# A change to a kernel

A Trainium2 kernel in raw Bass. Each change is traced through the code before it is run; then its result is given, and at the end why.

## The inputs

From the reference program:

~~~python
D_MODEL = 1024
BATCH = 1
SEQ = 256
DEPTH = 2
DEC_BATCH = 8
DEC_SEQ = 8
PAST_LEN = 2048
PAGE_SIZE = 128
D_MIX = 2 * D_MODEL
HG_WIDTH = D_MIX // 2
HG_KDIM = 128
HG_HEADS = HG_WIDTH // HG_KDIM
HG_VDIM = HG_WIDTH // HG_HEADS
HG_CHUNK = 32
LB_FLOOR = 1e-30
M_DINNER = D_MIX - HG_WIDTH
M_HEADDIM = 64
M_HEADS = M_DINNER // M_HEADDIM
M_DSTATE = 128
M_GROUPS = 2
CONV_W = 4
CONV_DIM = M_DINNER + 2 * M_GROUPS * M_DSTATE
M_CHUNK = 64
DT_MIN = 0.001
DT_MAX = 0.1
D_FF = 2816
EPS = 1e-6
PROJ_SIZES = (HG_HEADS * HG_KDIM, HG_HEADS * HG_KDIM, HG_HEADS * HG_VDIM, HG_HEADS * HG_VDIM, M_DINNER, CONV_DIM, M_HEADS)
D_PROJ = sum(PROJ_SIZES)
PROJ_SPLITS = tuple(int(s) for s in np.cumsum(PROJ_SIZES)[:-1])
kernel_name = "hymba_hgrn2_mamba2_macaron_step"
_drawn_inputs = setup_inputs
def setup_inputs(seed: int = 0) -> dict:
    key = jax.random.key(seed)
    ks = jax.random.split(key, 24)
    f32 = jnp.float32
    def nrm(k, shape, fan):
        return jax.random.normal(k, shape, f32) * (fan ** -0.5)
    def gauss(k, shape, s=1.0):
        return jax.random.normal(k, shape, f32) * s
    dt = jnp.exp(jax.random.uniform(ks[9], (DEPTH, M_HEADS), f32) * (math.log(DT_MAX) - math.log(DT_MIN)) + math.log(DT_MIN))
    return {
        "x_prompt": gauss(ks[0], (BATCH, SEQ, D_MODEL)),
        "x_sample": gauss(ks[1], (DEC_BATCH, DEC_SEQ, D_MODEL)),
        "state_hgrn": gauss(ks[2], (DEPTH, DEC_BATCH, HG_HEADS, HG_KDIM, HG_VDIM), 0.5),
        "state_ssm": gauss(ks[3], (DEPTH, DEC_BATCH, M_HEADS, M_HEADDIM, M_DSTATE), 0.5),
        "state_conv": gauss(ks[4], (DEPTH, DEC_BATCH, CONV_W - 1, CONV_DIM)),
        "w_in": nrm(ks[5], (DEPTH, D_MODEL, D_PROJ), D_MODEL),
        "hg_lb_logits": gauss(ks[6], (DEPTH, HG_HEADS * HG_KDIM)),
        "conv_w": nrm(ks[7], (DEPTH, CONV_W, CONV_DIM), CONV_W),
        "conv_b": gauss(ks[8], (DEPTH, CONV_DIM), 0.02),
        "dt_bias": dt + jnp.log(-jnp.expm1(-dt)),
        "a_log": jnp.log(jax.random.uniform(ks[10], (DEPTH, M_HEADS), f32, minval=1.0, maxval=16.0)),
        "d_skip": 1.0 + gauss(ks[11], (DEPTH, M_HEADS), 0.1),
        "hg_norm_w": 1.0 + gauss(ks[12], (DEPTH, HG_WIDTH), 0.05),
        "ssm_norm_w": 1.0 + gauss(ks[13], (DEPTH, M_DINNER), 0.05),
        "w_out": nrm(ks[14], (DEPTH, D_MIX, D_MODEL), D_MIX),
        "ffn1_w_gate": nrm(ks[15], (DEPTH, D_MODEL, D_FF), D_MODEL),
        "ffn1_w_up": nrm(ks[16], (DEPTH, D_MODEL, D_FF), D_MODEL),
        "ffn1_w_down": nrm(ks[17], (DEPTH, D_FF, D_MODEL), D_FF),
        "ffn2_w_gate": nrm(ks[18], (DEPTH, D_MODEL, D_FF), D_MODEL),
        "ffn2_w_up": nrm(ks[19], (DEPTH, D_MODEL, D_FF), D_MODEL),
        "ffn2_w_down": nrm(ks[20], (DEPTH, D_FF, D_MODEL), D_FF),
        "norm_gain": 1.0 + gauss(ks[21], (DEPTH, 6, D_MODEL), 0.05),
    }
def setup_inputs(seed=0):
    import zlib
    import numpy as np
    out = dict(_drawn_inputs(seed))
    spreads = {}
    factors = {}
    for name, (base, spread) in spreads.items():
        noise = np.random.default_rng([zlib.crc32(name.encode()), seed]).standard_normal(out[name].shape)
        drawn = base * np.exp(spread * noise) if base else spread * noise
        out[name] = __import__('jax').numpy.asarray(drawn.astype(out[name].dtype))
    for name, factor in factors.items():
        out[name] = (out[name] * factor).astype(out[name].dtype)
    return out
~~~

## The kernel

This version passes the check below. Parts that the changes do not touch are left out, as marked.

~~~python
from contextlib import ExitStack
import concourse.bass as bass
from concourse import mybir
F32 = mybir.dt.float32
F32R = mybir.dt.float32r
I32 = mybir.dt.int32
U8 = mybir.dt.uint8
ACT = mybir.ActivationFunctionType
ALU = mybir.AluOpType
ds = bass.ds
P = 128
LAYERS = 2
D = 1024
DT_ = D // P
SEQ = 256
NB, SL = 8, 8
NS = NB * SL
T = SEQ + NS
FF = 2816
FT = FF // P
KD = 128
HH_ = 8
HG = 4
MH, HD = 16, 64
PAIRS = MH // 2
CT = 12
CW = 4
PADP = CW - 1 + SEQ
PADS = CW - 1 + SL
XBW = PADP + NB * PADS
# ... lines 31 to 35 left out
QSCALE = KD ** -0.5
UNIT = 2048
# ... lines 38 to 48 left out
C_GAIN, C_HGN, C_SSN, C_CB, C_CW, C_LBF, C_OML, C_DSK, C_DTB, C_A, C_END = (
# ... lines 50 to 54 left out
ROWS = ((slice(0, 128), slice(0, 2)), (slice(0, 64), slice(2, 3)))
class Signal:
    def __init__(self, ctx, nc, name, per_layer, before=0):
        self.sem = ctx.enter_context(nc.semaphore(name))
        self.per_layer, self.before = per_layer, before
    def after(self, l, n):
        return l * self.per_layer + (n + self.before)
# ... lines 62 to 64 left out
def build(nc, a, o, ctx):
    base = (nc.sbuf_base + 31) // 32 * 32
    top = nc.sbuf_usable_end
    def place(name, shape, dtype, at):
        size = 4 if dtype in (F32, F32R, I32) else 1
        n = size
        for s in shape[1:]:
            n *= s
        assert at + n <= top, (name, at + n, top)
        return nc.alloc_sbuf_tensor_at(name, shape, dtype, offset=at), (at + n + 31) // 32 * 32
    at = base
    X, at = place("X", [P, DT_, T], F32, at)
    at_xh = at
    XH, at = place("XH", [P, DT_, T], F32R, at)
    at_xl = at
    XL, at = place("XL", [P, DT_, T], F32R, at)
    at_hh = at
    HH, at = place("HH", [P, FT, T], F32R, at)
    at_hl = at
    HL, at = place("HL", [P, FT, T], F32R, at)
    RAW, at = place("RAW", [P, 2, UNIT], F32, at)
    WH, at = place("WH", [P, 2, UNIT], F32R, at)
    WL, at = place("WL", [P, 2, UNIT], F32R, at)
    IDENT, at = place("IDENT", [P, P], F32, at)
    ONES, at = place("ONES", [P, P], F32, at)
    TRI, at = place("TRI", [P, P], F32, at)
    USTR, at = place("USTR", [P, P], F32, at)
# ... lines 92 to 98 stand in the diff
    PAR, at = place("PAR", [P, C_END], F32, at)
    EPST, at = place("EPST", [P, 1], F32, at)
    FREE, at = place("FREE", [P, 1], F32, at)
    FREEV, at = place("FREEV", [P, 1], F32, at)
    ROOT, at = place("ROOT", [P, T], F32, at)
    RINV, at = place("RINV", [P, T], F32, at)
    WDT, at = place("WDT", [P, DT_, MH], F32, at)
    DTT, at = place("DTT", [P, 3, MH], F32, at)
    DTW, at = place("DTW", [P, 5, 3, MH], F32, at)
    AT, at = place("AT", [P, 3, MH], F32, at)
    REM, at = place("REM", [P, 4, MH], F32, at)
    CUMS, at = place("CUMS", [P, 3, MH], F32, at)
    arena = at
    XROW, e = place("XROW", [P, 3, D], F32, arena)
    PROWA, e = place("PROWA", [NROW_A, LAYERS, P], F32, e)
    PROWB, e = place("PROWB", [48, LAYERS, P], F32, e)
# ... lines 115 to 120 left out
    IBK, e = place("IBK", [NS, NB], I32, e)
    FB, e = place("FB", [NS, 2, NB], F32, e)
    LBW, e = place("LBW", [P, 8, 8], F32, e)
    YROW = XROW
    MS, e = place("MS", [P, DT_, T], F32, arena)
    SQ, e = place("SQ", [P, DT_, T], F32, e)
    SG, e = place("SG", [P, 2, 2, T], F32, e)
    HF, e = place("HF", [P, 2, 2, T], F32, e)
    SR, e = place("SR", [P, 2, 2, T], F32, e)
    XN = MS
    PRE0, e = place("PRE0", [P, HG, T], F32, arena)
    KF0, e = place("KF0", [P, HG, T], F32, e)
    QF0, e = place("QF0", [P, HG, T], F32, e)
    GO0, e = place("GO0", [P, HG, T], F32, e)
    PRE1, _ = place("PRE1", [P, HG, T], F32, at_hh + 8 * T * 4)
    KF1, _ = place("KF1", [P, HG, T], F32, at_hh + 12 * T * 4)
# ... lines 137 to 142 stand in the diff
    SQO, _ = place("SQO", [P, HG, T], F32, at_w)
    RTO, _ = place("RTO", [P, T], F32, at_w + HG * T * 4)
    VF0, e = place("VF0", [P, HG, T], F32, e)
    PROJ = ((PRE0, KF0, QF0, VF0, GO0), (PRE1, KF1, QF1, VF1, GO1))
    APR, e = place("APR", [P, 2, HG, P], F32, e)
# ... lines 148 to 154 stand in the diff
    S1, e0 = place("S1", [P, HG, KD], F32, e0)
    S2, e1 = place("S2", [P, HG, KD], F32, e1)
    assert e0 <= at_hl and e1 <= at_hl + FT * T * 4
    at_xb = arena
    XB, e = place("XB", [P, CT, XBW], F32, arena)
    at_acc = e
    ACC, e = place("ACC", [P, 2, 4, XBW], F32, e)
    XC, e = place("XC", [P, CT, T], F32, e)
    Z, _ = place("Z", [P, PAIRS, T], F32, at_hl + 8 * T * 4)
    at_dtx = e
    DTX, e = place("DTX", [P, 3, MH * HD], F32, e)
    BTOK, e = place("BTOK", [P, 3, 2 * P], F32, e)
    GM, em = place("GM", [P, 3, 2, P], F32, at_hh + tail + NB * KD * 4)
    assert em <= at_hl
    CROW, ec = place("CROW", [NB * 3 * 4, CT * P // 4], F32, at_hh + tail + (NB + HG) * KD * 4)
    assert ec <= at_hl
    CS, e2 = place("CS", [P, CT, 27], F32, at_acc)
    SIN2, e6 = place("SIN2", [P, NB, KD], F32, at_acc)
# ... lines 173 to 175 left out
    HSIN2 = [place(f"HSIN2{g}", [P, NB, KD], F32, at_hh + (4, 12)[g] * T * 4)[0] for g in range(2)]
    HSIN = [(SIN0, SIN1, s) for s in HSIN2]
    CO, _ = place("CO", [27, CT * P], F32, at_hh + 8 * T * 4)
# ... lines 179 to 182 left out
    STS, e4 = place("STS", [NS, 2, 2, NS], F32, e4)
# ... lines 184 to 187 left out
    HTS, e5 = place("HTS", [P, NB, P], F32, at_xl)
    BMK, e5 = place("BMK", [NS, NB // 2, P], F32, e5)
    CUMT, e5 = place("CUMT", [32 + MH, T], F32, e5)
    assert e5 <= at_hh
    SQS, _ = place("SQS", [P, PAIRS, T], F32, at_xb)
    PS = ctx.enter_context(nc.psum_tensor("PS", [P, 8, 512], F32))
# ... lines 194 to 197 left out
    def sig(name, per_layer=0, before=0):
        return Signal(ctx, nc, name, per_layer, before)
    consts_done = sig("consts_done")
# ... lines 201 to 208 left out
    const_step = sig("const_step")
# ... lines 210 to 237 left out
    w_ready = sig("w_ready", 2 * 16)
    tree_ready = sig("tree_ready", 2 * 14)
    score_ready = sig("score_ready", 2 * 8)
    picked = sig("picked", 2 * 8)
    vturn_ready = sig("vturn_ready", 2 * 3)
    vtok_ready = sig("vtok_ready", 2 * 3)
    kturn_ready = sig("kturn_ready", 2 * 3)
    ktok_ready = sig("ktok_ready", 2 * 3)
    sp1_ready = sig("sp1_ready", 2)
    s1_ready = sig("s1_ready", 2)
    sp2_ready = sig("sp2_ready", 2)
    s2_ready = sig("s2_ready", 2)
    s2_stored = sig("s2_stored", 2 * 16, 16)
    hs_in = tuple(sig(f"hs_in{s}", 2 * 16 * n) for s, n in enumerate(SLOT_HEADS))
    hs_stored = tuple(sig(f"hs_stored{s}", 2 * 16 * n, 16) for s, n in enumerate(SLOT_HEADS))
    vm_ready = sig("vm_ready", HH_)
# ... lines 254 to 259 stand in the diff
    oroot_ready = sig("oroot_ready", 2)
    orinv_ready = sig("orinv_ready", 2)
    obc_ready = sig("obc_ready", 4)
    gor_ready = sig("gor_ready", 4)
    ohg_ready = sig("ohg_ready", HH_, 1)
    ohh_ready = sig("ohh_ready", 2)
    ohl_ready = sig("ohl_ready", 2, 1)
    wdt_in = sig("wdt_in", 16)
    dtp_ready = sig("dtp_ready", 1)
    dt_step = sig("dt_step", 20)
    dt_exp = sig("dt_exp", 4)
    remp_ready = sig("remp_ready", 1)
    rem_ready = sig("rem_ready", 3)
    cum_ready = sig("cum_ready", 4)
    crow_in = sig("crow_in", 16)
    cturn_ready = sig("cturn_ready", 1)
    zeros_ready = sig("zeros_ready", 1)
# ... lines 277 to 279 left out
    acc_ready = sig("acc_ready", CT)
# ... lines 281 to 329 left out
    def _(sp):
        sp.dma_start(XROW[:, 0:2, :], a["x_prompt"][0].rearrange("(n p) d -> p n d", p=P)).then_inc(x_rows_in.sem, 16)
        sp.dma_start(XROW[0:NS, 2, :], a["x_sample"].rearrange("b t d -> (b t) d")).then_inc(x_rows_in.sem, 16)
        with nc.allow_non_contiguous_dma("small parameter rows"):
            r = 0
            for name, n in (("norm_gain", 48), ("hg_norm_w", 8), ("ssm_norm_w", 8), ("conv_b", 12),
                            ("hg_lb_logits", 8)):
                src = a[name]
                if name == "norm_gain":
                    src = src.rearrange("l g d -> l (g d)")
                sp.dma_start(PROWA[r:r + n, :, :], src.rearrange("l (r p) -> r l p", p=P)).then_inc(params_in.sem, 16)
                r += n
            sp.dma_start(PROWB[:, :, :], a["conv_w"].rearrange("l j (c p) -> (j c) l p", p=P)).then_inc(params_in.sem, 16)
            for hh in range(2):
                for l in range(LAYERS):
                    src = a["d_skip"].rearrange("l (i h) -> h l i", h=2)[hh:hh + 1, l, :]
                    sp.dma_start(PALL[64 * hh:64 * hh + 64, l, C_DSK:C_DSK + PAIRS],
                                 src.broadcast_to([64, PAIRS])).then_inc(params_in.sem, 16)
            for name, c in (("dt_bias", C_DTB), ("a_log", C_A)):
                src = a[name].rearrange("(o l) h -> o l h", o=1)
                sp.dma_start(PALL[:, :, c:c + MH], src.broadcast_to([P, LAYERS, MH])).then_inc(params_in.sem, 16)
        def fetch_columns(l, w, u, c0):
            slot, n, _ = u
            sp.wait_ge(lo_ready.sem, lo_ready.after(l, n) + (1 - 2))
            src = w[ds(l, 1), :, ds(c0, 256)].rearrange("o (k p) c -> p (o k) c", p=P)
            sp.dma_start(RAW[:, slot, :].rearrange("p (k c) -> p k c", c=256), src).then_inc(raw_landed[slot].sem, 16)
        def fetch_rows(l, w, u, r0):
            slot, n, _ = u
            sp.wait_ge(lo_ready.sem, lo_ready.after(l, n) + (1 - 2))
            src = w[ds(l, 1), ds(r0, 256), :].rearrange("o (k p) c -> p (o k) c", p=P)
            sp.dma_start(RAW[:, slot, :].rearrange("p (k c) -> p k c", c=D), src).then_inc(raw_landed[slot].sem, 16)
# ... lines 361 to 399 left out
            for i in range(PAIRS):
                ssm_states_out(l, i)
                if i + 3 < PAIRS:
                    ssm_state_in(l, i + 3)
            for i in range(2):
                fetch_rows(l, a["w_out"], unit(U_OUT + 4, i), i * 512 + 1024)
                fetch_rows(l, a["w_out"], unit(U_OUT + 5, i), i * 512 + 1280)
            ffn(l, U_UP2, U_DOWN2, "ffn2_w_gate", "ffn2_w_up", "ffn2_w_down")
        for n in range(3):
            sp.wait_ge(yout_ready.sem, n + 1)
            dst = (o["y_prompt"][0][n * P:(n + 1) * P, :] if n < 2 else o["y_sample"].rearrange("b t d -> (b t) d"))
            sp.dma_start(dst, YROW[0:TILES[n][1], n, :]).then_inc(y_stored.sem, 16)
        sp.wait_ge(y_stored.sem, 48)
    @block.gpsimd
    def _(pool):
        nc.gpsimd.iota(IT[:], pattern=[[1, P]], base=0, channel_multiplier=0).then_inc(iota_done.sem, 1)
# ... lines 416 to 429 stand in the diff
            nc.gpsimd.memset(ASM[:], 0.0).then_inc(hgz_ready.sem, 1)
            for h in range(HG):
                pool.wait_ge(vtok_ready.sem, vtok_ready.after(l, g * 3 + 2))
                if h:
                    pool.wait_ge(upd_ready.sem, upd_ready.after(l, g * 4 + h))
                if g == 1 and h == 0:
# ... lines 436 to 444 stand in the diff
                    PROJ[g][0][:, h, SEQ + SL - 1:T:SL].rearrange("p (b o) -> p b o", o=1).broadcast_to([P, NB, KD]),
                    ALU.mult).then_inc(decayed.sem, 1)
        def blocked_keys(g):
            nc.gpsimd.tensor_tensor(
                BMK[:], BTOK[0:NS, 2, g * P:(g + 1) * P].rearrange("p (o v) -> p o v", o=1).broadcast_to([NS, NB // 2, P]),
                BLK4[:].rearrange("p (b o) -> p b o", o=1).broadcast_to([NS, NB // 2, P]), ALU.mult).then_inc(bmk_ready.sem, 1)
        def mamba(l):
            pool.wait_ge(xc_ready.sem, xc_ready.after(l, 6))
            nc.gpsimd.tensor_tensor(CS[:, :, 0:3], XB[:, :, SEQ:PADP],
                                    ONES[:, 0:1].rearrange("p (a b) -> p a b", a=1).broadcast_to([P, CT, 3]),
                                    ALU.mult).then_inc(cs_ready.sem, 1)
            nc.gpsimd.tensor_copy(
                CS[:, :, 3:27].rearrange("p c (b j) -> p c b j", j=3),
                XB[:, :, PADP:].rearrange("p c (b j) -> p c b j", j=PADS)[:, :, :, SL:]).then_inc(cs_ready.sem, 1)
            pool.wait_ge(rem_ready.sem, rem_ready.after(l, 3))
            pool.wait_ge(cs_ready.sem, cs_ready.after(l, 2))
            for j, n in enumerate(TURNS):
                tn = TILES[n][1]
                pool.wait_ge(dtx_ready.sem, dtx_ready.after(l, j + 1))
                nc.gpsimd.tensor_tensor(
                    WX[0:tn, n, :].rearrange("p (h d) -> p h d", d=HD),
                    DTX[0:tn, n, :].rearrange("p (h d) -> p h d", d=HD),
                    REM[0:tn, n, :].rearrange("p (h o) -> p h o", o=1).broadcast_to([tn, MH, HD]),
                    ALU.mult).then_inc(wx_ready.sem, 1)
            nc.gpsimd.tensor_tensor(
                WXB[:].rearrange("p (h d) -> p h d", d=HD), DTX[:, 0, :].rearrange("p (h d) -> p h d", d=HD),
                REM[:, 3, :].rearrange("p (h o) -> p h o", o=1).broadcast_to([P, MH, HD]), ALU.mult).then_inc(wx_ready.sem, 1)
            pool.wait_ge(btok_ready.sem, btok_ready.after(l, 3))
            blocked_keys(0)
            for i in range(PAIRS):
# ... lines 475 to 477 left out
                nc.gpsimd.tensor_tensor(
                    s[:], s[:],
                    EC[:, i % 2, SEQ + SL - 1:T:SL].rearrange("p (b o) -> p b o", o=1).broadcast_to([P, NB, P]),
# ... lines 481 to 484 left out
        def ffn(l, f):
            def pair(j, par):
                pool.wait_ge(sg_ready.sem, sg_ready.after(l, j) + 1)
                nc.gpsimd.tensor_tensor(SR[:, par], SG[:, par],
                                        RINV[:].rearrange("p (o t) -> p o t", o=1).broadcast_to([P, 2, T]),
# ... lines 490 to 501 left out
    def _(act):
# ... lines 503 to 511 left out
        act.wait_ge(consts_done.sem, 1)
# ... lines 513 to 572 left out
        def hgrn_state_in(l, g, h):
            s = h % 3
            act.wait_ge(hs_stored[s].sem, hs_stored[s].after(l, 16 * (g * SLOT_HEADS[s] + h // 3)))
            act.dma_start(HSIN[g][s][:],
                          a["state_hgrn"][ds(l, 1), :, ds(g * 4 + h, 1)].rearrange("o b h k v -> k (o b h) v")
                          ).then_inc(hs_in[s].sem, 16)
        def projected(l, g, c):
# ... lines 580 to 584 left out
            h = slice(2 * (c % 2), 2 * (c % 2) + 2)
# ... lines 586 to 595 left out
        def conv_input(l, j):
# ... lines 597 to 601 left out
            copy(XB[:, 2 * j:2 * j + 2, CW - 1:PADP], PS[:, 6:8, 0:SEQ]).then_inc(xb_ready.sem, 1)
            copy(XB[:, 2 * j:2 * j + 2, PADP:].rearrange("p c (b j) -> p c b j", j=PADS)[:, :, :, CW - 1:],
                 PS[:, 6:8, SEQ:T].rearrange("p c (b j) -> p c b j", j=SL)).then_inc(xb_ready.sem, 1)
        def values(l, g):
            for j, n in enumerate(TURNS):
                tn = TILES[n][1]
                act.wait_ge(vturn_ready.sem, vturn_ready.after(l, g * 3 + j + 1))
                copy(VTOK[0:tn, n, :], PS[0:tn, 4 + j % 2, :]).then_inc(vtok_ready.sem, 1)
# ... lines 610 to 618 left out
        def conv_silu(l, q):
            act.wait_ge(tap_ready.sem, tap_ready.after(l, 12 * q + 12))
            nc.scalar.activation(XC[:, 4 * q:4 * q + 4, 0:SEQ], ACC[:, q % 2, :, 0:SEQ], ACT.Silu).then_inc(xc_ready.sem, 1)
            nc.scalar.activation(
                XC[:, 4 * q:4 * q + 4, SEQ:].rearrange("p c (b j) -> p c b j", j=SL),
                ACC[:, q % 2, :, PADP:].rearrange("p c (b j) -> p c b j", j=PADS)[:, :, :, 0:SL], ACT.Silu).then_inc(xc_ready.sem, 1)
# ... lines 625 to 630 left out
        def hgrn(l, g):
            def beside(place):
                for j in BESIDE[g][place]:
                    projected(l, 1, j) if g == 0 else conv_input(l, j)
# ... lines 635 to 639 left out
            for i in range(1, 8):
                beside(i)
            if g == 1:
                act.wait_ge(cturn_ready.sem, cturn_ready.after(l, 1))
                for c in range(3):
                    copy(XB[:, c::3, PADP:].rearrange("p q (b j) -> p q b j", j=PADS)[:, :, :, 0:CW - 1],
                         PS[:, 5, c * 96:(c + 1) * 96].rearrange("p (b j q) -> p q b j", b=NB, q=4)).then_inc(pads_ready.sem, 1)
            for j, n in enumerate(TURNS):
                tn = TILES[n][1]
                act.wait_ge(kturn_ready.sem, kturn_ready.after(l, g * 3 + j + 1))
                copy(KTOK[0:tn, n, :], PS[0:tn, j % 2, :]).then_inc(ktok_ready.sem, 1)
            if g == 1:
                hgrn_state_in(l, 1, 2)
            act.wait_ge(sp1_ready.sem, sp1_ready.after(l, g + 1))
            copy(S1[:], PS[:, 4, :].rearrange("p (h v) -> p h v", v=KD)).then_inc(s1_ready.sem, 1)
            act.wait_ge(s2_ready.sem, s2_ready.after(l, g + 1))
# ... lines 656 to 664 stand in the diff
                act.dma_start(o["hgrn_sample"][ds(l, 1), :, ds(g * 4 + h, 1)].rearrange("o b h k v -> k (o b h) v"),
                              HSIN[g][h % 3][:]).then_inc(hs_stored[h % 3].sem, 16)
                if h == 0:
                    hgrn_state_in(l, g, 3)
            act.wait_ge(ostat_ready.sem, ostat_ready.after(l, g + 1))
            nc.scalar.activation(RTO[:], PS[:, 4, 0:T], ACT.Sqrt, bias=EPST[:], scale=1.0 / KD).then_inc(oroot_ready.sem, 1)
            if g == 0:
                beside(12)
                values(l, 1)
            else:
                gate(l, 0)
            act.wait_ge(ohg_ready.sem, ohg_ready.after(l, g * 4 + 4))
            if g == 1:
                act.wait_ge(hs_stored[2].sem, hs_stored[2].after(l, 16))
            copy(HH[:, 4 * g:4 * g + 4, :], SQO[:]).then_inc(ohh_ready.sem, 1)
        def softplus(l):
# ... lines 681 to 688 left out
        def mamba(l):
# ... lines 690 to 702 left out
            for r in (slice(0, MH), slice(32, 32 + MH)):
# ... lines 704 to 706 left out
            def decays(i):
# ... lines 708 to 716 left out
                for h in range(2):
                    r = slice(HD * h, HD * h + HD)
# ... lines 719 to 785 left out
    def _(dve):
        V = nc.vector
        def split_lo(l, u):
            slot, n, _ = u
            dve.wait_ge(hi_ready.sem, hi_ready.after(l, n) + 1)
            V.tensor_tensor(WL[:, slot, :], RAW[:, slot, :], WH[:, slot, :].bitcast(F32), ALU.subtract).then_inc(lo_ready.sem, 1)
# ... lines 792 to 800 left out
        V.memset(ONES[:], 1.0).then_inc(const_step.sem, 1)
        V.memset(EPST[:], EPS).then_inc(const_step.sem, 1)
        dve.wait_ge(iota_done.sem, 3)
        V.tensor_tensor(IX[:], IT[:], IS[:], ALU.bitwise_xor).then_inc(const_step.sem, 1)
        V.tensor_tensor(FIT[:], IT[:], IS[:], ALU.subtract).then_inc(const_step.sem, 1)
        dve.wait_ge(const_step.sem, 4)
        V.tensor_copy(FIX[:], IX[:]).then_inc(const_step.sem, 1)
        V.tensor_scalar(IDENT[:], FIT[:], 0.0, None, ALU.is_equal).then_inc(const_step.sem, 1)
        V.tensor_scalar(TRI[:], FIT[:], 0.0, None, ALU.is_ge).then_inc(const_step.sem, 1)
        V.tensor_scalar(USTR[:], FIT[:], 0.0, None, ALU.is_lt).then_inc(const_step.sem, 1)
        dve.wait_ge(const_step.sem, 8)
        V.scalar_tensor_tensor(TRI8[:], FIX[0:NS, 0:NS], 8.0, TRI[0:NS, 0:NS], ALU.is_lt, ALU.mult).then_inc(const_step.sem, 1)
        V.scalar_tensor_tensor(USTR8[:], FIX[0:NS, 0:NS], 8.0, USTR[0:NS, 0:NS], ALU.is_lt, ALU.mult).then_inc(const_step.sem, 1)
        V.tensor_tensor(FIT[:], FIX[:], TRI[:], ALU.mult).then_inc(const_step.sem, 1)
        dve.wait_ge(const_step.sem, 11)
        for i in range(8):
            V.tensor_scalar(FGE[:, i], FIT[:], float(1 << i), None, ALU.is_ge).then_inc(const_step.sem, 1)
        dve.wait_ge(const_step.sem, 19)
        V.tensor_copy(MASK[:, 0], IDENT[:]).then_inc(const_step.sem, 1)
        V.tensor_tensor(MASK[:, 1:8], FGE[:, 0:7], FGE[:, 1:8], ALU.subtract).then_inc(const_step.sem, 1)
        V.tensor_scalar(FB[:, 0], IBK[:], 0.0, None, ALU.is_ge).then_inc(const_step.sem, 1)
        V.tensor_scalar(FB[:, 1], IBK[:], float(SL), None, ALU.is_ge).then_inc(const_step.sem, 1)
        for h in range(HG):
            V.tensor_scalar(SEL[:, h], IS[:], 32.0 * h, None, ALU.is_equal).then_inc(const_step.sem, 1)
# ... lines 825 to 832 stand in the diff
        V.tensor_copy(PALL[:, :, 0:C_CW], pa[:, :, 0:C_CW]).then_inc(params_done.sem, 1)
        V.tensor_copy(LBW[:, 0:2], pa[:, :, C_CW:NROW_A]).then_inc(params_done.sem, 1)
        V.tensor_copy(PALL[:, :, C_CW:C_LBF], PS[:, 7, 0:96].rearrange("p (l c) -> p l c", l=2)).then_inc(params_done.sem, 1)
        dve.wait_ge(params_done.sem, 3)
        V.tensor_scalar(PALL[:, :, C_GAIN + 8:C_GAIN + 16], PALL[:, :, C_GAIN + 8:C_GAIN + 16], 0.5, None, ALU.mult).then_inc(params_done.sem, 1)
        V.tensor_scalar(PALL[:, :, C_GAIN + 40:C_GAIN + 48], PALL[:, :, C_GAIN + 40:C_GAIN + 48], 0.5, None, ALU.mult).then_inc(params_done.sem, 1)
        V.tensor_tensor(LBW[:, 2], LBW[:, 0], LBW[:, 1], ALU.max).then_inc(lb_step.sem, 1)
        dve.wait_ge(lb_step.sem, 1)
        V.tensor_tensor(LBW[:, 3], LBW[:, 0], LBW[:, 2], ALU.subtract).then_inc(lb_step.sem, 1)
        V.tensor_tensor(LBW[:, 4], LBW[:, 1], LBW[:, 2], ALU.subtract).then_inc(lb_step.sem, 1)
        dve.wait_ge(lb_exp.sem, 2)
        V.tensor_tensor(LBW[:, 5], LBW[:, 3], LBW[:, 4], ALU.add).then_inc(lb_step.sem, 1)
        dve.wait_ge(lb_step.sem, 4)
        V.reciprocal(LBW[:, 6], LBW[:, 5]).then_inc(lb_step.sem, 1)
        dve.wait_ge(lb_step.sem, 5)
        V.tensor_tensor(LBW[:, 3], LBW[:, 3], LBW[:, 6], ALU.mult).then_inc(lb_step.sem, 1)
        V.tensor_tensor(LBW[:, 4], LBW[:, 4], LBW[:, 6], ALU.mult).then_inc(lb_step.sem, 1)
        dve.wait_ge(lb_step.sem, 7)
        V.tensor_tensor(LBW[:, 5], LBW[:, 3], LBW[:, 4], ALU.add).then_inc(lb_step.sem, 1)
        V.tensor_tensor(LBW[:, 0], LBW[:, 3], LBW[:, 3], ALU.subtract).then_inc(lb_step.sem, 1)
        dve.wait_ge(lb_step.sem, 9)
        V.tensor_tensor(LBW[:, 1], LBW[:, 5], LBW[:, 3], ALU.subtract).then_inc(lb_step.sem, 1)
# ... lines 855 to 860 left out
        def low(l, i, c):
            dve.wait_ge(xh_ready.sem, xh_ready.after(l, 4 * i + c + 1))
            V.tensor_tensor(XL[:, 2 * c:2 * c + 2], XN[:, 2 * c:2 * c + 2], XH[:, 2 * c:2 * c + 2].bitcast(F32),
                            ALU.subtract).then_inc(xl_ready.sem, 1)
# ... lines 865 to 906 left out
        def ffn(l, f, up, down):
            def pair(j, par, hl, gate, up_):
# ... lines 909 to 911 left out
                V.tensor_tensor(SG[:, par], PS[:, 4 * par:4 * par + 2, 0:T],
                                RINV[:].rearrange("p (o t) -> p o t", o=1).broadcast_to([P, 2, T]), ALU.mult).then_inc(gr_ready.sem, 1)
# ... lines 914 to 919 left out
                V.tensor_tensor(HL[:, hl, :], HF[:, par], HH[:, hl, :].bitcast(F32), ALU.subtract).then_inc(hl_ready.sem, 1)
# ... lines 921 to 923 left out
            pair(11 * f + 10, 0, slice(20, 22), unit(up + 20), unit(up + 21))
# ... lines 925 to 930 left out
        def halves(buf, m):
# ... lines 932 to 934 left out
            v = buf[:, :, 0:SEQ].rearrange("p h (n two m) -> p h n two m", two=2, m=m)
            return v[:, :, :, 0, :], v[:, :, :, 1, :]
        def last(half, m):
            return (half[:, :, m - 1:m] if len(half.shape) == 3 else half[:, :, :, m - 1:m]).broadcast_to(list(half.shape))
        def pick(l, g, i):
            b = 3 * (i % 2)
            for n in range(2):
                q = V.copy_predicated(APR[:, n], MASK[:, i:i + 1, :].broadcast_to([P, HG, P]),
                                      PS[:, b + n, :].rearrange("p (h t) -> p h t", t=P))
            if i < 4:
                q = V.copy_predicated(ASM[:], MASK[0:NS, i:i + 1, 0:NS].broadcast_to([NS, HG, NS]),
                                      PS[0:NS, b + 2, 0:HG * NS].rearrange("p (h t) -> p h t", t=NS))
            q.then_inc(picked.sem, 1)
        def decays(l, g):
            pre, kf = PROJ[g][0:2]
            dve.wait_ge(fsig_ready.sem, fsig_ready.after(l, g * 4 + 4))
            for h in range(HG):
# ... lines 952 to 963 left out
        def hgrn(l, g):
            PRE, KF, QF, _, GO = PROJ[g]
            def beside(place):
                for j in BESIDE[g][place]:
                    split_lo(l, ahead(unit(U_IN + 8 + 8 * g + j)))
# ... lines 969 to 971 left out
            for i, m in enumerate(LEVELS, 1):
                w1, w2 = halves(W[:, i % 2], m)
                k1, _ = halves(KF[:], m)
                _, q2 = halves(QF[:], m)
                s1, _ = halves(SUF[:], m)
# ... lines 977 to 979 left out
                V.tensor_tensor(w1, k1, s1, ALU.mult).then_inc(w_ready.sem, 1)
                V.tensor_tensor(w2, q2, p2, ALU.mult).then_inc(w_ready.sem, 1)
                if i > 2:
                    beside(i - 2)
                V.tensor_tensor(s1, s1, last(p2, m), ALU.mult).then_inc(tree_ready.sem, 1)
                dve.wait_ge(tree_ready.sem, tree_ready.after(l, g * 14 + 2 * i - 1))
                dve.wait_ge(score_ready.sem, score_ready.after(l, g * 8 + i))
                V.tensor_tensor(p2, p2, last(p1, m), ALU.mult).then_inc(tree_ready.sem, 1)
                pick(l, g, i - 1)
            dve.wait_ge(tree_ready.sem, tree_ready.after(l, g * 14 + 14))
            V.tensor_tensor(W[:, 0], QF[:], PRE[:], ALU.mult).then_inc(w_ready.sem, 1)
            beside(6)
            dve.wait_ge(picked.sem, picked.after(l, g * 8 + 7))
            dve.wait_ge(score_ready.sem, score_ready.after(l, g * 8 + 8))
            V.tensor_tensor(W[:, 1], KF[:], SUF[:], ALU.mult).then_inc(w_ready.sem, 1)
            pick(l, g, 7)
            beside(7)
            dve.wait_ge(sp2_ready.sem, sp2_ready.after(l, g + 1))
            dve.wait_ge(s1_ready.sem, s1_ready.after(l, g + 1))
            dve.wait_ge(s2_stored.sem, s2_stored.after(l, g * 16))
            for h in range(HG):
# ... lines 1001 to 1006 stand in the diff
                V.tensor_tensor(s, s, PS[:, 4:6, :], ALU.add).then_inc(snew_ready.sem, 1)
                beside(8 + h)
                if g == 1 and h < 3:
                    older_tap(l, 0, h)
            if g == 0:
                decays(l, 1)
            dve.wait_ge(oroot_ready.sem, oroot_ready.after(l, g + 1))
            V.reciprocal(RTO[:], RTO[:]).then_inc(orinv_ready.sem, 1)
            dve.wait_ge(go_ready.sem, go_ready.after(l, g * 2 + 2))
            for j in range(2):
                dve.wait_ge(obc_ready.sem, obc_ready.after(l, g * 2 + j + 1))
                h = slice(2 * j, 2 * j + 2)
                V.tensor_tensor(GO[:, h], GO[:, h], PS[:, 4:6, 0:T], ALU.mult).then_inc(gor_ready.sem, 1)
            dve.wait_ge(gor_ready.sem, gor_ready.after(l, g * 2 + 2))
            for h in range(HG):
                V.scalar_tensor_tensor(SQO[:, h], PS[:, h, 0:T], col(C_HGN + 4 * g + h), GO[:, h],
                                       ALU.mult, ALU.mult).then_inc(ohg_ready.sem, 1)
            if g == 0:
                beside(12)
# ... lines 1026 to 1028 left out
            c = slice(4 * g, 4 * g + 4)
            V.tensor_tensor(HL[:, c, :], SQO[:], HH[:, c, :].bitcast(F32), ALU.subtract).then_inc(ohl_ready.sem, 1)
        def dt_first(l):
            dve.wait_ge(dtp_ready.sem, dtp_ready.after(l, 1))
            for r, n in ROWS:
                V.tensor_tensor(DTW[r, 0, n], PS[r, 7, 0:48].rearrange("p (n h) -> p n h", h=MH)[:, n],
                                PAR[r, C_DTB:C_DTB + MH].rearrange("p (o h) -> p o h", o=1).broadcast_to([r.stop, n.stop - n.start, MH]),
# ... lines 1036 to 1039 left out
        def dt_rest(l):
# ... lines 1041 to 1052 left out
            step(9, lambda r, n: V.tensor_tensor(
                AT[r, n], DTT[r, n],
                PAR[r, C_A:C_A + MH].rearrange("p (o h) -> p o h", o=1).broadcast_to([r.stop, n.stop - n.start, MH]), ALU.mult))
        def spans(l, i):
# ... lines 1057 to 1061 left out
            for n, (t0, tn) in enumerate(TILES):
                for h in range(2):
                    q = V.tensor_scalar(ST[:, i % 2, n, h] if n < 2 else STS[:, i % 2, h], PS[0:tn, 4 + h, t0:t0 + tn],
                                        CUMS[0:tn, n, 2 * i + h:2 * i + h + 1], 0.0, ALU.subtract, ALU.min)
                if n:
                    q.then_inc(span_ready.sem, 1)
        def mamba(l):
# ... lines 1069 to 1074 left out
            for j, n in enumerate(TURNS):
# ... lines 1076 to 1078 left out
                V.tensor_tensor(DTX[0:tn, n, :].rearrange("p (h d) -> p h d", d=HD),
                                PS[0:tn, b:b + 2, :].rearrange("p b (h d) -> p (b h) d", d=HD),
                                DTT[0:tn, n, :].rearrange("p (h o) -> p h o", o=1).broadcast_to([tn, MH, HD]),
# ... lines 1082 to 1084 left out
                V.tensor_tensor(GM[0:tn, n, :, 0:tn], PS[0:tn, 6 + j % 2, 0:2 * P].rearrange("p (g t) -> p g t", g=2)[:, :, 0:tn],
                                tri[:].rearrange("p (o t) -> p o t", o=1).broadcast_to([tn, 2, tn]), ALU.mult).then_inc(gm_ready.sem, 1)
            dve.wait_ge(gm_ready.sem, gm_ready.after(l, 3))
            def weigh(i):
# ... lines 1089 to 1091 left out
                V.tensor_tensor(s, s, GM[:, 0:2, g:g + 1, :].broadcast_to([P, 2, 2, P]), ALU.mult).then_inc(st_ready.sem, 1)
                dve.wait_ge(e_ready.sem, e_ready.after(l, 4 * i + 2))
                s = STS[:, i % 2]
                V.tensor_tensor(s, s, GM[0:NS, 2, g:g + 1, 0:NS].broadcast_to([NS, 2, NS]), ALU.mult).then_inc(st_ready.sem, 1)
# ... lines 1096 to 1127 left out
            for c in range(4):
                dve.wait_ge(yh_ready.sem, yh_ready.after(l, c + 1))
                V.tensor_tensor(HL[:, 8 + 2 * c:10 + 2 * c, :], Z[:, 2 * c:2 * c + 2], HH[:, 8 + 2 * c:10 + 2 * c, :].bitcast(F32),
                                ALU.subtract).then_inc(yl_ready.sem, 1)
# ... lines 1132 to 1161 left out
    def _(pe):
        pe.wait_ge(consts_done.sem, 1)
        pe.wait_ge(x_rows_in.sem, 32)
        for n, (t0, tn) in enumerate(TILES):
            for k in range(DT_):
                c = (k % 4) * P
                q = pe.transpose(PS[:, 2 * n + k // 4, c:c + tn], XROW[0:tn, n, k * P:(k + 1) * P], IDENT[0:tn, 0:tn])
            q.then_inc(x_turned.sem, 1)
        pe.wait_ge(params_in.sem, 16 * 12)
        for l in range(LAYERS):
            pe.transpose(PS[:, 6, l * NROW_A:(l + 1) * NROW_A], PROWA[:, l, :], IDENT[0:NROW_A, 0:NROW_A])
            q = pe.transpose(PS[:, 7, l * 48:(l + 1) * 48], PROWB[:, l, :], IDENT[0:48, 0:48])
        q.then_inc(params_turned.sem, 1)
        pe.wait_ge(x_ready.sem, x_ready.before)
        for _ in range(2):
# ... lines 1177 to 1182 left out
        def by_columns(l, u, banks, arriving=None):
            slot, n, _ = u
# ... lines 1185 to 1191 left out
        def by_rows(l, u, k, first=False, last_=False):
            slot, n, _ = u
# ... lines 1194 to 1200 left out
        def stat(l, n, sem, per_tile, bank=0):
# ... lines 1202 to 1228 left out
        def scores(l, g, i):
            b = 3 * (i % 2)
            lhs, rhs = (PROJ[g][1][:], PROJ[g][2][:]) if i == 0 else (W[:, i % 2], W[:, i % 2])
            for h in range(HG):
# ... lines 1233 to 1236 left out
        def turn(src, n, bank, sem):
            t0, tn = TILES[n]
            for h in range(HG):
                q = pe.transpose(PS[0:tn, bank, h * KD:(h + 1) * KD], src[:, h, t0:t0 + tn], IDENT[:])
# ... lines 1241 to 1260 left out
        def hgrn(l, g):
            def beside(place):
                for j in BESIDE[g][place]:
                    u = 8 * g + j
                    if u:
                        s, n = evacuated(l, u - 1)
                        pe.wait_ge(s.sem, s.after(l, n))
                    by_columns(l, unit(U_IN + 8 + u), (6, 7))
# ... lines 1269 to 1281 left out
            for i in range(1, 8):
                pe.wait_ge(w_ready.sem, w_ready.after(l, g * 16 + 2 * i))
# ... lines 1284 to 1290 left out
                if i < 7:
                    beside(i)
            if g == 1:
                for c in range(3):
                    q = pe.transpose(PS[:, 5, c * 96:(c + 1) * 96], CROW[:, c * P:(c + 1) * P], IDENT[0:96, 0:96])
                q.then_inc(cturn_ready.sem, 1)
            beside(7)
            pe.wait_ge(w_ready.sem, w_ready.after(l, g * 16 + 16))
            for j, n in enumerate(TURNS):
                if j == 2:
                    pe.wait_ge(ktok_ready.sem, ktok_ready.after(l, g * 3 + 1))
                turn(W[:, 1], n, j % 2, kturn_ready)
            pe.wait_ge(picked.sem, picked.after(l, g * 8 + 8))
            for n, s in enumerate((sp1_ready, sp2_ready)):
                pe.wait_ge(ktok_ready.sem, ktok_ready.after(l, g * 3 + 2 * n + 1))
                if g == 1:
                    pe.wait_ge(pads_ready.sem, pads_ready.after(l, 3))
                for h in range(HG):
                    c = slice(h * KD, (h + 1) * KD)
                    q = pe.matmul(PS[:, 4 + n, c], KTOK[:, n, c], VTOK[:, n, c], start=True, stop=True)
                q.then_inc(s.sem, 1)
            pe.wait_ge(s1_ready.sem, s1_ready.after(l, g + 1))
            for h in range(HG):
                c = slice(h * KD, (h + 1) * KD)
                s = h % 3
                pe.wait_ge(hs_in[s].sem, hs_in[s].after(l, 16 * (g * SLOT_HEADS[s] + h // 3 + 1)))
                pe.matmul(PS[:, h, 0:P], VTOK[:, 0, c], APR[:, 0, h], start=True, stop=True)
# ... lines 1318 to 1338 stand in the diff
                q = pe.matmul(PS[32 * h:32 * h + 32, 4, 0:T], ONES[:, 0:32], SQO[:, h], start=True, stop=True)
            q.then_inc(ostat_ready.sem, 1)
            beside(12)
            if g == 1:
                pe.wait_ge(xb_ready.sem, xb_ready.after(l, 12))
                by_columns(l, unit(U_IN + 22), (6, 7))
            pe.wait_ge(orinv_ready.sem, orinv_ready.after(l, g + 1))
            for j in range(2):
                if j:
                    pe.wait_ge(gor_ready.sem, gor_ready.after(l, g * 2 + 1))
                for s in range(2):
                    q = pe.matmul(PS[:, 4 + s, 0:T], SEL[:, 2 * j + s], RTO[:], start=True, stop=True)
                q.then_inc(obc_ready.sem, 1)
        def mamba(l):
            for j in range(1, 4):
                b = 6 - 2 * (j % 2)
                if j == 1:
# ... lines 1356 to 1372 left out
            def running_sums(i):
# ... lines 1374 to 1376 left out
                for h in range(2):
                    r = slice(32 * h, 32 * h + MH)
                    c = 32 * h + 2 * i + h
                    q = pe.matmul(PS[:, 4 + h, 0:T], IDENT[r, c:c + 1].broadcast_to([MH, P]), CUMT[r, :], start=True, stop=True)
# ... lines 1381 to 1387 left out
            for j, n in enumerate(TURNS):
# ... lines 1389 to 1397 left out
                for k in range(10):
                    c = (k % 4) * P
                    q = pe.transpose(PS[0:tn, (b + k // 4) if k < 8 else bb, c:c + P], XC[:, k, t0:t0 + tn], IDENT[:])
# ... lines 1401 to 1413 left out
            for c in range(CT):
                q = pe.transpose(PS[0:27, 5 + c // 4, (c % 4) * P:(c % 4 + 1) * P], CS[:, c, :], IDENT[:])
# ... lines 1416 to 1418 left out
            for i in range(PAIRS):
                g = i // 4
                cc = slice(i * P, (i + 1) * P)
# ... lines 1422 to 1440 left out
                for b in range(NB):
                    q = pe.transpose(PS[:, 6 + b // 4, (b % 4) * P:(b % 4 + 1) * P], SIN[i % 3][:, b], IDENT[:])
# ... lines 1443 to 1446 left out
                for b in range(2):
                    r = slice(32 * b, 32 * b + 32)
# ... lines 1449 to 1453 left out
                pe.matmul(PS[:, 1, P:SEQ], HT1[:, cc], XC[:, 10 + g, P:SEQ], start=True, stop=True)
                for b in range(NB):
                    t = SEQ + SL * b
                    q = pe.matmul(PS[:, 1, t:t + SL], HTS[:, b], XC[:, 10 + g, t:t + SL], start=True, stop=True)
# ... lines 1458 to 1463 left out
            for g in range(2):
                for b, t, n in SPARE:
                    for k in range(4):
                        q = pe.matmul(PS[:, b + 4 * g, T:T + n], ONES[:], SQS[:, 4 * g + k, t:t + n], start=False, stop=(k == 3),
                                      skip_group_check=True)
# ... lines 1469 to 1487 left out
        for k in range(DT_):
            if k % 2 == 0:
                pe.wait_ge(x_ready.sem, x_ready.after(LAYERS, 0) - 3 + k // 2)
            for n, (t0, tn) in enumerate(TILES):
                q = pe.transpose(PS[0:tn, 2 * n + k // 4, (k % 4) * P:(k % 4 + 1) * P], X[:, k, t0:t0 + tn], IDENT[:])
# ... lines 1493 to 1497 left out
_OUTS = (("y_prompt", (1, SEQ, D)), ("y_sample", (NB, SL, D)),
         ("hgrn_prompt", (LAYERS, 1, HH_, KD, KD)), ("ssm_prompt", (LAYERS, 1, MH, HD, P)),
         ("conv_prompt", (LAYERS, 1, CW - 1, CT * P)), ("hgrn_sample", (LAYERS, NB, HH_, KD, KD)),
         ("ssm_sample", (LAYERS, NB, MH, HD, P)), ("conv_sample", (LAYERS, NB, CW - 1, CT * P)))
def kernel(**inputs):
# ... lines 1503 to 1511 left out
    return tuple(r.results[0][name] for name, _ in _OUTS)
~~~

## The check

Each version is built for the chip and then run in the instruction-level simulator with its race detector on. The run must end, and the outputs must be finite and agree with the reference within bounds. A version can fail by a data race, a semaphore race, a deadlock, NaN or inf, wrong values, a read of memory that it has not written, or a refusal by the build. The simulator fills memory that was never written with NaN and refuses most reads of bytes that still belong to an earlier tile.

## Change 1, to the kernel above

~~~diff
--- before.py
+++ after.py
@@ -92,7 +92,6 @@
     TRI8, at = place("TRI8", [NS, NS], F32, at)
     USTR8, at = place("USTR8", [NS, NS], F32, at)
     MASK, at = place("MASK", [P, 8, P], U8, at)
-    BLK, at = place("BLK", [NS, NB], F32, at)
     BLK4, at = place("BLK4", [NS, NB // 2], F32, at)
     SEL, at = place("SEL", [P, HG, P], F32, at)
     PALL, at = place("PALL", [P, LAYERS, C_END], F32, at)
@@ -137,6 +136,7 @@
     QF1, _ = place("QF1", [P, HG, T], F32, at_hl + 8 * T * 4)
     VF1, _ = place("VF1", [P, HG, T], F32, at_hl + 12 * T * 4)
     GO1, _ = place("GO1", [P, HG, T], F32, at_hl + 4 * T * 4)
+    QM, _ = place("QM", [P, 2, HG, P], F32, e)
     SUF, e = place("SUF", [P, HG, T], F32, e)
     at_w = e
     W, e = place("W", [P, 2, HG, T], F32, e)
@@ -148,7 +148,8 @@
     ASM, e = place("ASM", [NS, HG, NS], F32, e)
     VTOK, e = place("VTOK", [P, 3, HG * KD], F32, e)
     KTOK, e = place("KTOK", [P, 3, HG * KD], F32, e)
-    VM, e = place("VM", [NS, NB, KD], F32, e)
+    VM, e = place("VM", [NS, NB // 2, KD], F32, e)
+    YT, e = place("YT", [P, 2, KD], F32, e)
     tail = 16 * T * 4
     SIN0, e0 = place("SIN0", [P, NB, KD], F32, at_hh + tail)
     SIN1, e1 = place("SIN1", [P, NB, KD], F32, at_hl + tail)
@@ -254,6 +255,9 @@
     upd_ready = sig("upd_ready", HH_)
     decayed = sig("decayed", HH_)
     snew_ready = sig("snew_ready", HH_)
+    qm_ready = sig("qm_ready", 2 * 3)
+    qs_ready = sig("qs_ready", HH_)
+    yt_ready = sig("yt_ready", HH_)
     o_ready = sig("o_ready", HH_)
     sqo_ready = sig("sqo_ready", HH_)
     ostat_ready = sig("ostat_ready", 2)
@@ -416,14 +420,24 @@
         nc.gpsimd.iota(IS[:], pattern=[[0, P]], base=0, channel_multiplier=1).then_inc(iota_done.sem, 1)
         nc.gpsimd.iota(IBK[:], pattern=[[-SL, NB]], base=0, channel_multiplier=1).then_inc(iota_done.sem, 1)
         def blocked(src, n):
-            return (src.rearrange("p (o v) -> p o v", o=1).broadcast_to([NS, NB, n]),
-                    BLK[:].rearrange("p (b o) -> p b o", o=1).broadcast_to([NS, NB, n]))
+            return (src.rearrange("p (o v) -> p o v", o=1).broadcast_to([NS, NB // 2, n]),
+                    BLK4[:].rearrange("p (b o) -> p b o", o=1).broadcast_to([NS, NB // 2, n]))
+        def parted_queries(l, g):
+            pool.wait_ge(w_ready.sem, w_ready.after(l, g * 16 + 16))
+            nc.gpsimd.memset(QM[:], 0.0).then_inc(qm_ready.sem, 1)
+            pool.wait_ge(qm_ready.sem, qm_ready.after(l, 3 * g + 1))
+            for r in range(2):
+                c = slice(SL * r, SL * r + SL)
+                nc.gpsimd.tensor_copy(
+                    QM[:, r].rearrange("p h (j c) -> p h j c", c=32)[:, :, :, c],
+                    W[:, 0, :, SEQ:T].rearrange("p h (j c) -> p h j c", c=2 * SL)[:, :, :, c]).then_inc(qm_ready.sem, 1)
         def hgrn(l, g):
             if g == 0:
                 pool.wait_ge(unit_done.sem, unit_done.after(l, U_IN + 1))
                 pool.wait_ge(ohl_ready.sem, ohl_ready.after(l, 0))
             else:
                 pool.wait_ge(w_ready.sem, w_ready.after(l, 16))
+                pool.wait_ge(qs_ready.sem, qs_ready.after(l, 4))
             one = ONES[:, 0:1].rearrange("p (a b) -> p a b", a=1).broadcast_to([P, HG, T])
             nc.gpsimd.tensor_tensor(SUF[:], one, one, ALU.mult).then_inc(hgz_ready.sem, 1)
             nc.gpsimd.memset(APR[:], 0.0).then_inc(hgz_ready.sem, 1)
@@ -436,9 +450,11 @@
                     pool.wait_ge(ohl_ready.sem, ohl_ready.after(l, 1))
                 nc.gpsimd.tensor_tensor(VM[:], *blocked(VTOK[0:NS, 2, h * KD:(h + 1) * KD], KD),
                                         ALU.mult).then_inc(vm_ready.sem, 1)
+                if h == 0:
+                    parted_queries(l, g)
                 if g == 1 and h == 0:
                     nc.gpsimd.memset(XB[:, :, 0:CW - 1], 0.0).then_inc(zeros_ready.sem, 1)
-                pool.wait_ge(o_ready.sem, o_ready.after(l, g * 4 + h + 1))
+                pool.wait_ge(qs_ready.sem, qs_ready.after(l, g * 4 + h + 1))
                 s = HSIN[g][h % 3]
                 nc.gpsimd.tensor_tensor(
                     s[:], s[:],
@@ -656,9 +672,9 @@
             act.dma_start(o["hgrn_prompt"][ds(l, 1), 0, ds(g * 4, 4)].rearrange("o h k v -> k (o h) v"),
                           S2[:]).then_inc(s2_stored.sem, 16)
             for h in range(HG):
+                beside(8 + h)
                 act.wait_ge(o_ready.sem, o_ready.after(l, g * 4 + h + 1))
                 nc.scalar.activation(SQO[:, h], PS[:, h, 0:T], ACT.Square).then_inc(sqo_ready.sem, 1)
-                beside(8 + h)
                 if g == 1 and h == 0:
                     newest_tap(l, 0)
                 act.wait_ge(snew_ready.sem, snew_ready.after(l, g * 4 + h + 1))
@@ -825,8 +841,7 @@
         dve.wait_ge(const_step.sem, 23 + HG)
         for h in range(2):
             r, c = slice(32 * h, 32 * h + 32), slice(4 * h, 4 * h + 4)
-            V.tensor_tensor(BLK4[r], FB[r, 0, c], FB[r, 1, c], ALU.subtract).then_inc(const_step.sem, 1)
-        V.tensor_tensor(BLK[:], FB[:, 0], FB[:, 1], ALU.subtract).then_inc(consts_done.sem, 1)
+            V.tensor_tensor(BLK4[r], FB[r, 0, c], FB[r, 1, c], ALU.subtract).then_inc((const_step, consts_done)[h].sem, 1)
         dve.wait_ge(params_in.sem, 16 * 12)
         dve.wait_ge(params_turned.sem, 1)
         pa = PS[:, 6, 0:2 * NROW_A].rearrange("p (l c) -> p l c", l=2)
@@ -1001,6 +1016,11 @@
                 q = V.scalar_tensor_tensor(S2[:, h], S1[:, h], PRE[:, h, SEQ - 1:SEQ], PS[:, 5, h * KD:(h + 1) * KD], ALU.mult, ALU.add)
             q.then_inc(s2_ready.sem, 1)
             for h in range(HG):
+                n = g * 4 + h
+                dve.wait_ge(qs_ready.sem, qs_ready.after(l, n + 1))
+                if n > 1:
+                    dve.wait_ge(o_ready.sem, o_ready.after(l, n - 1))
+                V.tensor_copy(YT[:, h % 2], PS[:, h, T:T + P]).then_inc(yt_ready.sem, 1)
                 dve.wait_ge(decayed.sem, decayed.after(l, g * 4 + h + 1))
                 dve.wait_ge(upd_ready.sem, upd_ready.after(l, g * 4 + h + 1))
                 s = HSIN[g][h % 3][:].rearrange("p (c b) v -> p c (b v)", c=2)
@@ -1318,21 +1338,28 @@
                 pe.matmul(PS[:, h, P:SEQ], VTOK[:, 1, c], APR[:, 1, h], start=True, stop=False, skip_group_check=True)
                 pe.matmul(PS[:, h, P:SEQ], S1[:, h], W[:, 0, h, P:SEQ], start=False, stop=True, skip_group_check=True)
                 pe.matmul(PS[:, h, SEQ:T], VTOK[0:NS, 2, c], ASM[:, h], start=True, stop=False, skip_group_check=True)
-                for b in range(NB):
-                    t = SEQ + SL * b
-                    q = pe.matmul(PS[:, h, t:t + SL], HSIN[g][s][:, b], W[:, 0, h, t:t + SL], start=False, stop=(b == NB - 1),
-                                  skip_group_check=True)
-                q.then_inc(o_ready.sem, 1)
+                if h == 0:
+                    pe.wait_ge(qm_ready.sem, qm_ready.after(l, 3 * g + 3))
+                for r in range(2):
+                    for j in range(4):
+                        p = slice(32 * j, 32 * j + 32)
+                        q = pe.matmul(PS[p, h, T:T + P], QM[:, r, h, p], HSIN[g][s][:, 2 * j + r], start=(r == 0), stop=(r == 1),
+                                      skip_group_check=True)
+                q.then_inc(qs_ready.sem, 1)
                 pe.wait_ge(vm_ready.sem, vm_ready.after(l, g * 4 + h + 1))
                 if h:
                     pe.wait_ge(snew_ready.sem, snew_ready.after(l, g * 4 + h))
                 else:
                     pe.wait_ge(s2_ready.sem, s2_ready.after(l, g + 1))
                 for b in range(2):
-                    q = pe.matmul(PS[:, 4 + b, :], KTOK[0:NS, 2, c], VM[:, 4 * b:4 * b + 4, :].rearrange("p b v -> p (b v)"),
-                                  start=True, stop=True)
+                    r = slice(32 * b, 32 * b + 32)
+                    q = pe.matmul(PS[:, 4 + b, :], KTOK[r, 2, c], VM[r].rearrange("p b v -> p (b v)"), start=True, stop=True)
                 q.then_inc(upd_ready.sem, 1)
                 beside(8 + h)
+                pe.wait_ge(yt_ready.sem, yt_ready.after(l, g * 4 + h + 1))
+                pe.matmul(PS[:, h, SEQ:T].rearrange("p (j c) -> p j c", c=2 * SL), YT[:, h % 2],
+                          IDENT[:].rearrange("p (j c) -> p j c", c=32)[:, :, 0:2 * SL], start=False, stop=True,
+                          skip_group_check=True).then_inc(o_ready.sem, 1)
             pe.wait_ge(snew_ready.sem, snew_ready.after(l, g * 4 + 4))
             pe.wait_ge(sqo_ready.sem, sqo_ready.after(l, g * 4 + 4))
             for h in range(HG):
~~~

### Trace

1. Hunks in order.
 - `BLK` removed.
 - `QM` [P,2,4,128] placed at `e`, the same start as `SUF`.
 - `VM` halved to [64,4,128]; `YT` [P,2,128] added.
 - Signals `qm_ready` (6 per layer), `qs_ready` (8) and `yt_ready` (8) added.
 - `blocked` uses `BLK4`; new `parted_queries` on GpSimd; group 1's `SUF` write also waits for `qs_ready` 4.
 - GpSimd decay waits for `qs_ready` instead of `o_ready`.
 - ScalarE's `beside(8 + h)` moves ahead of the `o_ready` wait.
 - `consts_done` is now incremented by the second `BLK4` half.
 - VectorE copies `PS[:, h, T:T+P]` to `YT`.
 - TensorE: eight token-major query-state matmuls into bank h columns 320..447, K=32 update matmuls, and a final turn-and-add matmul into columns 256..319 of bank h.

2. Space. `QM` takes 4096 bytes inside `SUF`'s 5120. `VM` shrinks by 2048 and `YT` adds 1024, so the arena shrinks.

3. `BLK4`. Rows 0:32 hold blocks 0..3 and rows 32:64 hold blocks 4..7. `VM[r]` for b=0 therefore holds sequences 0..3 (32 tokens), and for b=1 sequences 4..7. `KTOK[r, 2, c]` starts at partition 0 or 32 with K=32, both legal row tiles. The outputs go to separate banks 4 and 5, so two row tiles do not share a bank. Each output is 4*128 = 512 columns, one full bank. Summing over 32 rows loses only zero products.

4. Is the first `BLK4` half complete at `consts_done`? It increments `const_step` and the second half increments `consts_done`. VectorE is strict FIFO, and the old code likewise signalled from the last of the three. Nothing further is claimed.

5. `QM` contents. For r=0, j=1 the destination columns are 32..39 and the source is tokens 16..23, sequence 2 = 2j+r. For r=1, j=3 the columns are 104..111 and the source is tokens 56..63, sequence 7. The matmul uses `QM[:, r, h, p]` with `HSIN[g][s][:, 2 * j + r]`, which matches. The other columns are zero through the memset, and the copies wait for `3 * g + 1`. Output rows 32j..32j+15 hold 16 tokens. The last matmul picks `IDENT` columns 32j..32j+15, giving 64 outputs in token order. Shapes agree.

6. `QM` against `SUF` and `W`. The memset waits for `w_ready` 16 of the group, which is the product `KF*SUF`, the last `SUF` reader. Group 1's `SUF` write waits for `qs_ready` 4, the last group 0 `QM` read. `SQO` aliases `W[:,0]`, but its first write follows `o_ready` of head 0, which follows TensorE's wait for `qm_ready` 3. The source copies are done by then.

7. `YT` reuse. Head n writes slot n%2 after `o_ready.after(l, n - 1)`, meaning heads 0..n-2 are complete. For n=2 that is count 1, head 0. The slot is free.

8. Deadlock. TensorE increments `qs_ready`, issues the update, then waits for `yt_ready`. VectorE's head 0 copy needs `qs_ready` 1 only. For head 1 it needs `snew` of head 0, which needs `decayed` (GpSimd after `qs_ready`) and `upd_ready`, both before TensorE's wait. ScalarE's moved `beside` drains what TensorE issues before `o_ready`. No cycle shows in the printed lines.

9. PSUM written bits, bank h, head 0. `pe.matmul(PS[:, h, SEQ:T], VTOK[0:NS, 2, c], ASM[:, h], start=True, stop=False...)` puts the within-sequence part into columns 256..319 and sets their bits in all four quadrants. Does anything clear them before the adding matmul? Next come the query-state matmuls with `start=(r == 0)`. For r=0, j=0 the output is partitions 0..31, columns 320..447. The Trainium skill's PSUM page states that a starting matmul clears the bits over the whole 2 KiB bank on each quadrant it writes, leaving data in place. Columns 256..319 of quadrant 0 lose their bits; j=1,2,3 do the same for quadrants 1..3.

10. The r=1 matmuls have `start=False`. Each finds bits set by r=0 in its quadrant at columns 320..447 and adds properly, since starts of the other j touch other quadrants. `YT` is therefore correct.

11. The last matmul writes `PS[:, h, SEQ:T]` with `start=False, stop=True`. Its bits were cleared in all four quadrants, and no matmul between writes those columns: the updates use banks 4,5 and `beside` uses 6,7. By the same page a clear bit means overwrite. The `VTOK x ASM` product is lost, and columns 256..319 keep only the carried-state part. `skip_group_check=True` removes the group check that might have objected. The old loop ran `start=False` directly after the `ASM` matmul, so nothing stood between. This repeats for all heads, groups and layers.

12. Effect. The lost term is each decode token's attention to itself and earlier tokens of its 8-token sequence, a large share of HGRN's sample output. The values stay finite. They pass through `ACT.Square` and the gate to `w_out` and `y_sample`, and layer 1's states inherit the error.

13. `QM` against `ACC` in group 1. `XB` is 12*347*4 = 16656 bytes, so `ACC` begins at arena+16672 and its slot 0 ends at 22224. `QM` begins at arena+20480. Chunks 2 and 3 of slot 0 overlap `QM[:, 0]`. ScalarE calls `newest_tap(l, 0)` after `o_ready` of head 0, while TensorE still has to read `QM` for heads 1..3. If the argument means a group of four chunks, that is an unordered write over live data; if it means chunk 0 alone, the bytes end at 18060 and miss `QM`. The body is left out, so this stays possible rather than shown.

14. Weighing. The cleared bits of steps 9 to 11 are certain on every schedule and rest on printed lines. The `ACC` overlap would be reported as a race if `newest_tap` covers four chunks, but that is not printed. The forecast is finite wrong values, with a data race as the alternative.

Verdict before the run: it gives wrong values (chance of passing: 7 in 100).

### Result

The version failed with a data race.

~~~text
RaceCondition: Single-core race (core 0)
WRITE(ACC_122) without proper synchronization with prior op READ(QM_105) which is PE instruction #2937, but this WRITE is only synchronized with PE instructions through #2932.
Prior Instruction I-6786 :  PE Matmult out=[dt.float32@PS_set+832:[[4096, 32], [1, 128]]] in=[dt.float32@SIN1_118_set:[[1024, 128], [1, 128]], dt.float32@QM_105_set+128:[[1024, 128], [1, 32]]] start_tensor_calc=True stop_tensor_calc=False tile_size=(128, 32) tile_position=(0, 0) 
Current Instruction I-1350 : ACT Activation out=[dt.float32@ACC_122_set+1041:[[2776, 128], [1, 344]]] in=[dt.float32@XB_121_set+1044:[[4164, 128], [1, 344]], dt.float32@PAR_67_set+67:[[180, 128], [1, 1]], dt.float32@PAR_67_set+115:[[180, 128], [1, 1]], 0] func=ActivationFunctionType.Identity  update:S[acc_ready]++1
~~~

## Trying a fix

Step 13: `ACC_122_set+1041` is chunk 3 of slot 0, written by ScalarE over `QM_105_set+128`, head 1's queries, still read by PE #2937. `W[:, 1]`, dead after `kturn_ready`, can hold `QM`. Steps 9 to 11's lost term needs `start=False`; the `ASM` start already cleared those bits.

~~~diff
--- before.py
+++ after.py
@@ -137,5 +137,4 @@
     VF1, _ = place("VF1", [P, HG, T], F32, at_hl + 12 * T * 4)
     GO1, _ = place("GO1", [P, HG, T], F32, at_hl + 4 * T * 4)
-    QM, _ = place("QM", [P, 2, HG, P], F32, e)
     SUF, e = place("SUF", [P, HG, T], F32, e)
     at_w = e
@@ -143,4 +142,5 @@
     SQO, _ = place("SQO", [P, HG, T], F32, at_w)
     RTO, _ = place("RTO", [P, T], F32, at_w + HG * T * 4)
+    QM, _ = place("QM", [P, 2, HG, P], F32, at_w + HG * T * 4)
     VF0, e = place("VF0", [P, HG, T], F32, e)
     PROJ = ((PRE0, KF0, QF0, VF0, GO0), (PRE1, KF1, QF1, VF1, GO1))
@@ -425,4 +425,5 @@
         def parted_queries(l, g):
             pool.wait_ge(w_ready.sem, w_ready.after(l, g * 16 + 16))
+            pool.wait_ge(kturn_ready.sem, kturn_ready.after(l, 3 * g + 3))
             nc.gpsimd.memset(QM[:], 0.0).then_inc(qm_ready.sem, 1)
             pool.wait_ge(qm_ready.sem, qm_ready.after(l, 3 * g + 1))
@@ -1344,5 +1345,5 @@
                     for j in range(4):
                         p = slice(32 * j, 32 * j + 32)
-                        q = pe.matmul(PS[p, h, T:T + P], QM[:, r, h, p], HSIN[g][s][:, 2 * j + r], start=(r == 0), stop=(r == 1),
+                        q = pe.matmul(PS[p, h, T:T + P], QM[:, r, h, p], HSIN[g][s][:, 2 * j + r], start=False, stop=(r == 1),
                                       skip_group_check=True)
                 q.then_inc(qs_ready.sem, 1)
~~~

`QM` takes 4096 of the 5120 bytes of `W[:, 1]` after its last turn; `RTO` is written there only after `ostat_ready`, behind every `QM` read. The query matmuls overwrite clear bits and leave the `ASM` bits set. The new `kturn_ready` wait delays `zeros_ready`, a small deadlock risk if a left-out line needs it early. `XC`, which also overlaps, is likely written only after `ostat_ready`. A pass is likely. Chance of passing: 84 in 100.

The patched version passed the check.

The run confirms that `QM` in `W[:, 1]` together with `start=False` passes; no hunk was run alone, and the patched version was not run on a chip. The patch cures the race by moving `QM` off `ACC`. It gives up zeroing `QM` while `W[:, 1]` is still being turned. Of the query matmuls only those with `r=0` overwrite clear bits; those with `r=1` find the bits set and add. That `XC` is written late was a guess at left-out lines. Group 1's `qs_ready` 4 wait can go: GpSimd already waited for that count at group 0's last head.

## Why change 1 failed

Where two tensors share bytes, the first write of the later one to a shared byte must be ordered after the last access of the earlier one to it; between two engines that takes a semaphore chain. Here ScalarE's tap follows only head 0's `o_ready`, while heads 1 to 3 still read `QM`. The message's counts fit: head 1's first query matmul, #2937, is the fifth matmul after the one that increments that `o_ready`, #2932. Before the change these bytes held `SUF`, whose last printed read ends before `w_ready` 16, ahead of the taps. A chip could be harmed: the Trainium skill's overview says engines run in parallel and are ordered only by semaphores, so TensorE could load convolution values as queries.

The trace in hindsight. Step 13 found the right buffers, call and missing order, but left "if the argument means a group of four chunks" open, and step 14 ranked it second. Printed lines pointed to the answer: `ACC` is `[P, 2, 4, XBW]`, `acc_ready` counts `CT` per layer, and `conv_silu(l, q)` waits for `12 * q + 12` taps and reads all four chunks of `ACC[:, q % 2]`. With `older_tap(l, 0, h)` called for three h, 12 counts are likely 3 taps times 4 chunks, so index 0 means chunks 0 to 3.

Steps 9 to 11 describe a second fault that stands by the PSUM page. It was not run to a value, and the patched version removes it together with the race. Step 14's forecast of finite wrong values was false: the check reported the data race.

To carry over. When a new buffer is laid over a dead one in a hand-placed arena, compute its byte range against every tensor that shares bytes with it, and check that the first write of each to a shared byte is ordered after the last access of the one before to it. Take an index's extent from shapes and semaphore counts when the function body is not printed.
